# A change to a kernel

A Trainium2 kernel in raw Bass for eight cores. Each change is traced through the code before it is run; then its result is given, and at the end why.

## The inputs

From the reference program:

~~~python
D_MODEL = 2048
BATCH = 8
SEQ = 2048
DEPTH = 1
GRID_W = 64
Q_BLOCK = 128
A_HEADS = 8
A_HEAD_DIM = 64
A_V_DIM = 2 * A_HEAD_DIM
A_WIDTH = A_HEADS * A_V_DIM
B_HEADS = 8
B_KV_HEADS = 2
B_GROUP = B_HEADS // B_KV_HEADS
B_HEAD_DIM = 128
B_WIDTH = B_HEADS * B_HEAD_DIM
ROPE_SECTION = B_HEAD_DIM // 2
ROPE_THETA = 10000.0
N_BRANCHES = 2
IN_SIZES = (
    A_HEADS * 2 * A_HEAD_DIM,
    A_HEADS * 2 * A_HEAD_DIM,
    A_WIDTH,
    A_WIDTH,
    B_HEADS * B_HEAD_DIM,
    B_KV_HEADS * B_HEAD_DIM,
    B_KV_HEADS * B_HEAD_DIM,
    B_WIDTH,
    N_BRANCHES * D_MODEL,
)
IN_COLS = sum(IN_SIZES)
NORM_EPS = 1e-6
def setup_inputs(seed: int = 0) -> dict:
    key = jax.random.key(seed)
    ks = jax.random.split(key, 16)
    f32 = jnp.float32
    def gain(k, n):
        return (jnp.ones((DEPTH, n), f32) + 0.01 * jax.random.normal(k, (DEPTH, n), f32))
    return {
        "x": jax.random.normal(ks[0], (BATCH, SEQ, D_MODEL), f32),
        "norm_g": gain(ks[1], D_MODEL),
        "w_in": jax.random.normal(ks[2], (DEPTH, D_MODEL, IN_COLS), f32) * D_MODEL ** -0.5,
        "a_lambda_q1": 0.1 * jax.random.normal(ks[3], (DEPTH, A_HEAD_DIM), f32),
        "a_lambda_k1": 0.1 * jax.random.normal(ks[4], (DEPTH, A_HEAD_DIM), f32),
        "a_lambda_q2": 0.1 * jax.random.normal(ks[5], (DEPTH, A_HEAD_DIM), f32),
        "a_lambda_k2": 0.1 * jax.random.normal(ks[6], (DEPTH, A_HEAD_DIM), f32),
        "a_subln_g": gain(ks[7], A_V_DIM),
        "b_qnorm_g": gain(ks[8], B_HEAD_DIM),
        "b_knorm_g": gain(ks[9], B_HEAD_DIM),
        "w_proj_a": jax.random.normal(ks[10], (DEPTH, A_WIDTH, D_MODEL), f32) * A_WIDTH ** -0.5,
        "w_proj_b": jax.random.normal(ks[11], (DEPTH, B_WIDTH, D_MODEL), f32) * B_WIDTH ** -0.5,
        "w_out": jax.random.normal(ks[12], (DEPTH, D_MODEL, D_MODEL), f32) * D_MODEL ** -0.5,
        "final_g": jnp.ones((D_MODEL,), f32) + 0.01 * jax.random.normal(ks[13], (D_MODEL,), f32),
    }
~~~

## The kernel

This version passes the check below. Parts that the changes do not touch are left out, as marked.

~~~python
import math
from contextlib import ExitStack
import numpy as np
import concourse.bass as bass
import concourse.mybir as mybir
from concourse.bass_utils import run_bass_kernel_spmd
F32 = mybir.dt.float32
BF16 = mybir.dt.bfloat16
U8 = mybir.dt.uint8
AF = mybir.ActivationFunctionType
ALU = mybir.AluOpType
AX = mybir.AxisListType
S = 2048
D = 2048
KC = 16
NB = 16
BS = 512
TB = 4
HS = 1024
INC = 10752
OFF_AQ, OFF_AK, OFF_AV, OFF_AG = 0, 1024, 2048, 3072
OFF_BQ, OFF_BK, OFF_BV, OFF_BG, OFF_GM = 4096, 5120, 5376, 5632, 6656
EPS = 1e-6
GRID_W = 64
NROW = BS // GRID_W
LAM_INIT = 0.8 - 0.6 * math.exp(0.0)
NW = 5
NDELTA = (2 * S - 128 - 512) // 128 + 1
SCRB = 54784
SEMS = ("sm", "xt", "pj", "vt", "sc", "pv", "ep", "nr", "gt", "ot",
        "xb", "pa", "ex", "er", "nm", "sg", "rn",
        "ut", "pd", "vv", "st", "eo", "ro", "mg", "rs", "fo",
        "dc0", "dcid", "dx0", "dx1", "dabt", "dbm", "daug", "dqx", "dkx", "drope",
        "dwout", "dfg", "do0", "do1") + tuple(f"dw{i}" for i in range(NW))
class Counts:
    def __init__(self, sems, known):
        self.sems = sems
        self.total = {}
        self.value = {}
        self.known = known
    def up(self, name, key, by=1):
        self.total[name] = self.total.get(name, 0) + by
        self.value[(name, key)] = self.total[name]
        return self.sems[name], by
    def of(self, name, key):
        return self.sems[name], (self.known[(name, key)] if self.known else 1)
class Eng:
    def __init__(self, eng):
        self.eng = eng
        self.seen = {}
    def wait_ge(self, sem, value):
        if self.seen.get(id(sem), 0) < value:
            self.seen[id(sem)] = value
            self.eng.wait_ge(sem, value)
def weight_order():
    out = []
    for h in range(8):
        out += [("A", h, x) for x in "qkvg"]
    for gk in range(2):
        out += [("B", gk, "k"), ("B", gk, "v")]
        for hq in range(4):
            out += [("B", gk * 4 + hq, "q"), ("B", gk * 4 + hq, "g")]
    for half in range(2):
        for c in range(16):
            out += [("E", half, c, x) for x in "abyz"]
    return out
def program(nc, known):
    def din(name, shape):
        return nc.dram_tensor(name, list(shape), F32, kind="ExternalInput").ap()
    x_d = din("x", [S, D])
    win_d = din("w_in", [D, INC])
    wpa_d = din("w_proj_a", [1024, D])
    wpb_d = din("w_proj_b", [1024, D])
    wout_d = din("w_out", [D, D])
    pcol_d = din("pcol", [128, 19])
    lamv_d = din("lamv", [128, 256])
    fg_d = din("fgb", [128, D])
    cid_d = din("cident", [128, 384])
    cbias_d = din("cbias", [128, 2 * 896])
    abt_d = din("abt", [128, 8 * NDELTA])
    qaug_d = din("qaug", [128, S])
    kaug_d = din("kaug", [128, S])
    crope_d = din("crope", [128, 256])
    out_d = nc.dram_tensor("out", [S, D], F32, kind="ExternalOutput").ap()
    stack = ExitStack()
    sems = {n: stack.enter_context(nc.semaphore("s_" + n)) for n in SEMS}
    C = Counts(sems, known)
    up, of = C.up, C.of
    def sb(name, shape, dt):
        return nc.alloc_sbuf_tensor(name, list(shape), dt).ap()
    uT = sb("uT", [128, KC * S], BF16)
    uT3 = uT.rearrange("p (k s) -> p k s", k=KC)
    oag = sb("oag", [128, 8 * S], BF16)
    oag3 = oag.rearrange("p (k s) -> p k s", k=8)
    obg = sb("obg", [128, 8 * S], BF16)
    obg3 = obg.rearrange("p (k s) -> p k s", k=8)
    wsl = sb("wsl", [128, NW * KC * 128], BF16)
    wsl4 = wsl.rearrange("p (n k c) -> p n k c", n=NW, k=KC)
    CID = sb("cid", [128, 384], BF16)
    ident = CID[:, 0:128]
    ones = CID[:, 128:256]
    swapm = CID[:, 256:384]
    PCOL = sb("pcol_s", [128, 19], F32)
    LAMV = sb("lamv_s", [128, 256], F32)
    SMALL = sb("small", [128, 64], F32)
    SSQ = sb("ssq", [128, 4 * NB], F32)
    LPROD = sb("lprod", [128, 128], F32)
    SCR = sb("scr", [128, SCRB], U8)
    gcol = PCOL[:, 0:16]
    sub_col = PCOL[:, 16:17]
    gains = {"q": PCOL[:, 17:18], "k": PCOL[:, 18:19]}
    prod, ev, lam = SMALL[:, 0:2], SMALL[:, 2:4], SMALL[:, 4:5]
    neglam, sub08 = SMALL[:, 5:6], SMALL[:, 6:7]
    PSA = nc.alloc_psum_tensor("psA", [128, 2048], F32).ap()
    PSB = nc.alloc_psum_tensor("psB", [128, 2048], F32).ap()
    PS = [(PSA if j < 4 else PSB)[:, (j % 4) * 512:(j % 4 + 1) * 512] for j in range(8)]
    def ps_bf(j):
        return PS[j][:, 0:256].bitcast(BF16)
    def pair(b):
        return PSA[:, b * 512:(b + 2) * 512]
    place = [0]
    def carve(nbytes, dt):
        ap = SCR[:, place[0]:place[0] + nbytes]
        place[0] += (nbytes + 31) // 32 * 32
        assert place[0] <= SCRB
        return ap.bitcast(dt)
    xs = [carve(D * 4, F32) for _ in range(2)]
    xb = [carve(D * 2, BF16) for _ in range(2)]
    junk = carve(D * 2, BF16)
    place[0] = 0
    QX = [carve(S * 2, BF16) for _ in range(2)]
    KX = [carve(S * 2, BF16) for _ in range(2)]
    vvA = carve(S * 2, BF16)
    sgA = carve(S * 2, BF16)
    Bm = carve(2 * 896 * 2, BF16)
    ABT = carve(8 * NDELTA * 4, F32)
    PPA = [carve(2 * BS * 2, BF16) for _ in range(2)]
    off_T = place[0]
    T = [carve(BS * 4, F32) for _ in range(8)]
# ... lines 140 to 142 left out
    SQ = SCR[:, off_T:off_T + S * 2].bitcast(BF16)
    SK = SCR[:, off_T + 4096:off_T + 4096 + S * 2].bitcast(BF16)
# ... lines 145 to 151 left out
    ROPE = carve(256 * 4, F32)
    rope3 = ROPE.rearrange("p (a b) -> p a b", a=4)
    PPB = [carve(2 * BS * 2, BF16) for _ in range(2)]
# ... lines 155 to 158 left out
    rsB = [carve(BS * 4, F32) for _ in range(2)]
# ... lines 160 to 170 left out
    FG = wsl[:, 0:2 * D].bitcast(F32)
    JK = wsl[:, 2 * D:3 * D]
    worder = weight_order()
    wslot = {k: i % NW for i, k in enumerate(worder)}
    def wo(kc):
        return (oag3 if kc < 8 else obg3)[:, kc % 8, :]
    TILES = [(qb, kb) for qb in range(TB) for kb in range(NB)]
    heads_b = [(gk, gk * 4 + hq, hq == 0) for gk in range(2) for hq in range(4)]
    def tensor_program(eng):
        pe = Eng(eng)
        g = [0]
        freed = {}
        def bank():
            j = g[0] % 2
            g[0] += 1
            if j in freed:
                pe.wait_ge(*of(*freed[j]))
            return j
        def proj(name, sem, tb, freed_by):
            j = bank()
            pe.wait_ge(*of("dw%d" % wslot[name], name))
            pe.wait_ge(*of("ut", (tb * 4 + 3, 3)))
            for kc in range(KC):
                r = eng.matmul(PS[j][:, :], lhsT=wsl4[:, wslot[name], kc, :],
                               rhs=uT3[:, kc, tb * BS:(tb + 1) * BS], start=(kc == 0), stop=(kc == KC - 1))
            r.then_inc(*up(sem, (name, tb)))
            freed[j] = freed_by
            return j
        pe.wait_ge(*of("dcid", 0))
        for nb in range(NB):
            pe.wait_ge(*of("xb", nb))
            for g4 in range(4):
                j = bank()
                for i in range(4):
                    kc = g4 * 4 + i
                    r = eng.transpose(ps_bf(j)[:, i * 128:(i + 1) * 128], xb[nb % 2][:, kc * 128:(kc + 1) * 128], ident)
                r.then_inc(*up("xt", (nb, g4)))
                freed[j] = ("ut", (nb, g4))
        for h in range(8):
            if h:
                pe.wait_ge(*of("er", (h - 1, 3)))
            for x, sem in (("q", "pa"), ("k", "pd"), ("v", "pa")):
                for tb in range(TB):
                    proj(("A", h, x), "pj", tb, (sem, (("A", h, x), tb)))
            for tb in range(TB):
                j = bank()
                pe.wait_ge(*of("pa", (("A", h, "v"), tb)))
                for i in range(4):
                    t0 = tb * BS + i * 128
# ... lines 220 to 222 left out
            for tb in range(TB):
                proj(("A", h, "g"), "pj", tb, ("sg", (("A", h, "g"), tb)))
            pe.wait_ge(*of("dqx", h))
            pe.wait_ge(*of("dkx", h))
            pe.wait_ge(*of("dbm", 0))
            pe.wait_ge(*of("vv", ("A", h, TB - 1)))
            pe.wait_ge(*of("sg", (("A", h, "g"), TB - 1)))
            npair = [0]
            pair_user = {}
            def next_pair():
                p = npair[0] % 2
                npair[0] += 1
                if p in pair_user:
                    pe.wait_ge(*of(*pair_user[p]))
                return p, (2, 3) if p == 0 else (0, 1)
# ... lines 238 to 251 left out
            def pvsm(i, qb, kb):
                pe.wait_ge(*of("ex", ("A", h, i)))
                if kb == 0 and (h or qb):
                    pe.wait_ge(*of("eo", (h, qb - 1) if qb else (h - 1, 3)))
                    pe.wait_ge(*of("ep", (h, qb - 1) if qb else (h - 1, 3)))
                for m in range(2):
                    p_ap = PPA[i % 2][:, m * BS:(m + 1) * BS]
                    eng.matmul(PS[4 + m][:, :], lhsT=vvA[:, kb * 128:(kb + 1) * 128], rhs=p_ap,
                               start=(kb == 0), stop=(kb == NB - 1))
                    r = eng.matmul(PS[6 + m][:, :], lhsT=ones, rhs=p_ap, start=(kb == 0), stop=(kb == NB - 1))
                r.then_inc(*up("pv", ("A", h, i)))
            def epi2(qb):
                p, banks = next_pair()
                pe.wait_ge(*of("st", (h, qb)))
                eng.matmul(PS[banks[0]][:, :], lhsT=ones, rhs=sqA, start=True, stop=True).then_inc(*up("nr", ("A", h, qb)))
                pair_user[p] = ("er", (h, qb))
# ... lines 268 to 279 left out
            def normrope(name):
                for tb in range(TB):
                    proj(name, "pj", tb, ("rn", (name, tb)))
                    pe.wait_ge(*of("st", (name, tb)))
                    if (name, tb) != (("B", 0, "k"), 0):
                        pe.wait_ge(*of("ro", nr_before[0]))
                        pe.wait_ge(*of("rs", nr_before[0]))
                    if tb == 0 and h:
                        pe.wait_ge(*of("ex", ("B", h - 1, 31)))
                    eng.matmul(PS[2][:, :], lhsT=ones, rhs=sqB[tb % 2], start=True, stop=True)
                    eng.matmul(PS[3][:, :], lhsT=swapm, rhs=kp[tb % 2], start=True, stop=True).then_inc(*up("nr", (name, tb)))
                    nr_before[0] = (name, tb)
# ... lines 292 to 337 left out
        for half in range(2):
            for c in range(16):
                for tb in range(2):
# ... lines 341 to 345 left out
                    elif n == 0:
                        pe.wait_ge(*of("ex", ("B", 7, 31)))
                        pe.wait_ge(*of("eo", ("B", 7, 3)))
                    b0 = 4 * (n % 2)
# ... lines 350 to 376 left out
    def scalar_program(eng):
        act = Eng(eng)
        act.wait_ge(*of("sm", "prod"))
        eng.activation(out=ev, in_=prod, func=AF.Exp).then_inc(*up("er", "ev"))
        for nb in range(NB):
            ss, ln, rr = (SSQ[:, k * NB + nb:k * NB + nb + 1] for k in range(3))
            act.wait_ge(*of("dx%d" % (nb % 2), nb))
            if nb:
                act.wait_ge(*of("nm", (nb - 1, 0)))
            eng.activation(out=junk, in_=xs[nb % 2], func=AF.Square, accum_out=ss).then_inc(*up("nm", (nb, 0)))
            act.wait_ge(*of("nm", (nb, 0)))
            eng.activation(out=ln, in_=ss, func=AF.Ln, scale=1.0 / D, bias=EPS).then_inc(*up("nm", (nb, 1)))
            act.wait_ge(*of("nm", (nb, 1)))
            eng.activation(out=rr, in_=ln, func=AF.Exp, scale=-0.5).then_inc(*up("nm", (nb, 2)))
            act.wait_ge(*of("nm", (nb, 2)))
            if nb >= 2:
                act.wait_ge(*of("xt", (nb - 2, 3)))
            eng.activation(out=xb[nb % 2], in_=xs[nb % 2], func=AF.Copy, scale=rr).then_inc(*up("xb", nb))
        def silu(name, em, sgx):
            for tb in range(TB):
                j = em[tb % 2]
                act.wait_ge(*of("pj", (name, tb)))
                if tb >= 2:
                    act.wait_ge(*of("sg", (name, tb - 2)))
                eng.activation(out=j, in_=PS[bank_of[(name, tb)]][:, :], func=AF.Exp, scale=-1.0).then_inc(*up("nm", (name, tb, 0)))
                act.wait_ge(*of("nm", (name, tb, 0)))
                eng.activation(out=j, in_=j, func=AF.Ln, bias=1.0).then_inc(*up("nm", (name, tb, 1)))
                act.wait_ge(*of("nm", (name, tb, 1)))
                eng.activation(out=j, in_=j, func=AF.Exp, scale=-1.0).then_inc(*up("nm", (name, tb, 2)))
        act.wait_ge(*of("ut", (NB - 1, 3)))
        for h in range(8):
            if h:
                act.wait_ge(*of("dqx", h - 1))
                act.wait_ge(*of("ro", (h - 1, 3)))
            for tb in range(TB):
                act.wait_ge(*of("pj", (("A", h, "q"), tb)))
                eng.activation(out=SQ[:, tb * BS:(tb + 1) * BS], in_=PS[bank_of[(("A", h, "q"), tb)]][:, :], func=AF.Copy,
                               scale=float(2.0 ** (h - 2))).then_inc(*up("pa", (("A", h, "q"), tb)))
            for tb in range(TB):
                act.wait_ge(*of("pj", (("A", h, "v"), tb)))
                eng.activation(out=vTA[:, tb * BS:(tb + 1) * BS], in_=PS[bank_of[(("A", h, "v"), tb)]][:, :],
                               func=AF.Copy).then_inc(*up("pa", (("A", h, "v"), tb)))
            silu(("A", h, "g"), emA, sgA)
            act.wait_ge(*of("dabt", 0))
            def exps(i, qb, kb):
                delta = qb * BS - kb * 128
                acol = h * NDELTA + (delta + S - 128) // 128
                b0 = pair_of[("A", h, i)]
                act.wait_ge(*of("sc", ("A", h, i)))
                if i >= 2:
                    act.wait_ge(*of("pv", ("A", h, i - 2)))
                eng.activation(out=PPA[i % 2], in_=pair(b0), func=AF.Exp, scale=float(2.0 ** (-(h + 1))),
                               bias=ABT[:, acol:acol + 1]).then_inc(*up("ex", ("A", h, i)))
            def epi1(qb):
                act.wait_ge(*of("pv", ("A", h, qb * 16 + 15)))
                if qb:
                    act.wait_ge(*of("ro", (h, qb - 1)))
                act.wait_ge(*of("vt", ("A", h, TB - 1)))
                act.wait_ge(*of("dqx", h))
                for m, rr in ((0, r1A), (1, r2A)):
                    eng.activation(out=rr, in_=PS[6 + m][:, :], func=AF.Ln).then_inc(*up("ep", (h, qb) if m else (h, qb, 0)))
                    act.wait_ge(*of("ep", (h, qb) if m else (h, qb, 0)))
                    eng.activation(out=rr, in_=rr, func=AF.Exp, scale=-1.0).then_inc(*up("rs", (h, qb, m)))
            def epi2(qb):
                act.wait_ge(*of("nr", ("A", h, qb)))
                act.wait_ge(*of("vt", ("A", h, TB - 1)))
                eng.activation(out=rsA, in_=PS[pair_of[("An", h, qb)]][:, :], func=AF.Ln, scale=1.0 / 128,
                               bias=EPS).then_inc(*up("er", (h, qb)))
                act.wait_ge(*of("er", (h, qb)))
                eng.activation(out=rsA, in_=rsA, func=AF.Exp, scale=-0.5).then_inc(*up("rn", (h, qb)))
            for i, (qb, kb) in enumerate(TILES):
                exps(i, qb, kb)
# ... lines 449 to 455 left out
        for gk, h, first in heads_b:
            def normrope(name):
                for tb in range(TB):
                    act.wait_ge(*of("pj", (name, tb)))
                    if raw_before[tb % 2] is not None:
                        act.wait_ge(*of("st", raw_before[tb % 2]))
                    eng.activation(out=raw[tb % 2], in_=PS[bank_of[(name, tb)]][:, :], func=AF.Copy).then_inc(*up("rn", (name, tb)))
                    act.wait_ge(*of("nr", (name, tb)))
                    if raw_before[tb % 2] is not None:
                        act.wait_ge(*of("ro", raw_before[tb % 2]))
                    eng.activation(out=rsB[tb % 2], in_=PS[2][:, :], func=AF.Ln, scale=1.0 / 128, bias=EPS).then_inc(*up("rs", (name, tb)))
                    act.wait_ge(*of("rs", (name, tb)))
                    eng.activation(out=rsB[tb % 2], in_=rsB[tb % 2], func=AF.Exp, scale=-0.5).then_inc(*up("xb", (name, tb)))
                    raw_before[tb % 2] = (name, tb)
            if h == 0:
                raw_before = [None, None]
            if first:
                normrope(("B", gk, "k"))
                for tb in range(TB):
                    act.wait_ge(*of("pj", (("B", gk, "v"), tb)))
                    if gk:
                        act.wait_ge(*of("vt", ("B", gk - 1, tb)))
                    eng.activation(out=vTB[:, tb * BS:(tb + 1) * BS], in_=PS[bank_of[(("B", gk, "v"), tb)]][:, :],
                                   func=AF.Copy).then_inc(*up("pa", (("B", gk, "v"), tb)))
            normrope(("B", h, "q"))
            silu(("B", h, "g"), emB, sgB)
            for p in range(33):
                if p < 32:
# ... lines 484 to 486 left out
                    eng.activation(out=PPB[p % 2], in_=pair(2 if p % 2 == 0 else 0), func=AF.Exp,
                                   scale=128.0 ** -0.5).then_inc(*up("ex", ("B", h, p)))
                if p and p % 8 == 0:
                    qb = p // 8 - 1
                    act.wait_ge(*of("pv", ("B", h, p - 1)))
                    if h or qb:
                        act.wait_ge(*of("eo", ("B", h, qb - 1) if qb else ("B", h - 1, 3)))
                    eng.activation(out=r1B, in_=PS[6 + qb % 2][:, :], func=AF.Ln).then_inc(*up("ep", ("B", h, qb)))
                    act.wait_ge(*of("ep", ("B", h, qb)))
                    eng.activation(out=r1B, in_=r1B, func=AF.Exp, scale=-1.0).then_inc(*up("nm", ("B", h, qb)))
        act.wait_ge(*of("eo", ("B", 7, 3)))
        act.wait_ge(*of("pv", ("B", 7, 31)))
        for n in range(64):
# ... lines 500 to 503 left out
            act.wait_ge(*of("pj", (("E", half, c, "a"), tb)))
            eng.activation(out=sa[n % 2], in_=PS[b0][:, :], func=AF.Sigmoid).then_inc(*up("gt", (n, 0)))
            act.wait_ge(*of("pj", (("E", half, c, "b"), tb)))
            eng.activation(out=sbt[n % 2], in_=PS[b0 + 1][:, :], func=AF.Sigmoid).then_inc(*up("gt", n))
        act.wait_ge(*of("pj", (("E", 1, 15, "z"), 1)))
        for ts in range(NB):
            ss, ln, rr = (SSQ[:, k * NB + ts:k * NB + ts + 1] for k in (3, 1, 2))
            act.wait_ge(*of("fo", (ts, 3)))
            if ts:
                act.wait_ge(*of("nm", ("E", ts - 1, 0)))
            eng.activation(out=JK, in_=xh[ts % 2], func=AF.Square, accum_out=ss).then_inc(*up("nm", ("E", ts, 0)))
            act.wait_ge(*of("nm", ("E", ts, 0)))
            eng.activation(out=ln, in_=ss, func=AF.Ln, scale=1.0 / D, bias=EPS).then_inc(*up("nm", ("E", ts, 1)))
            act.wait_ge(*of("nm", ("E", ts, 1)))
            eng.activation(out=rr, in_=ln, func=AF.Exp, scale=-0.5).then_inc(*up("nm", ("E", ts, 2)))
    def vector_program(eng):
        dve = Eng(eng)
        dve.wait_ge(*of("dc0", 1))
        eng.tensor_tensor(out=LPROD[:, :], in0=LAMV[:, 0:128], in1=LAMV[:, 128:256], op=ALU.mult).then_inc(*up("sm", "lprod"))
        dve.wait_ge(*of("sm", "lprod"))
        eng.reduce_sum(out=prod, in_=LPROD.rearrange("p (a b) -> p a b", a=2), axis=AX.X).then_inc(*up("sm", "prod"))
        dve.wait_ge(*of("er", "ev"))
        eng.tensor_tensor(out=lam, in0=SMALL[:, 2:3], in1=SMALL[:, 3:4], op=ALU.subtract).then_inc(*up("sm", "lam"))
        dve.wait_ge(*of("sm", "lam"))
        eng.tensor_scalar(out=neglam, in0=lam, scalar1=LAM_INIT, scalar2=-1.0, op0=ALU.add, op1=ALU.mult).then_inc(*up("sm", "neglam"))
        eng.tensor_scalar(out=sub08, in0=sub_col, scalar1=1.0 - LAM_INIT, scalar2=None, op0=ALU.mult).then_inc(*up("sm", "sub08"))
        for nb in range(NB):
            for g4 in range(4):
                dve.wait_ge(*of("xt", (nb, g4)))
                eng.tensor_tensor(out=uT3[:, g4 * 4:(g4 + 1) * 4, nb * 128:(nb + 1) * 128],
                                  in0=ps_bf((nb * 4 + g4) % 2).rearrange("p (a b) -> p a b", a=4),
                                  in1=gcol[:, g4 * 4:(g4 + 1) * 4].unsqueeze(2).to_broadcast([128, 4, 128]),
                                  op=ALU.mult).then_inc(*up("ut", (nb, g4)))
        def silu(name, em, sgx):
            for tb in range(TB):
                dve.wait_ge(*of("nm", (name, tb, 2)))
                eng.tensor_tensor(out=sgx[:, tb * BS:(tb + 1) * BS], in0=PS[bank_of[(name, tb)]][:, :], in1=em[tb % 2],
                                  op=ALU.mult).then_inc(*up("sg", (name, tb)))
        dve.wait_ge(*of("sm", "sub08"))
        for h in range(8):
            if h:
                dve.wait_ge(*of("dkx", h - 1))
                dve.wait_ge(*of("ro", (h - 1, 3)))
            for tb in range(TB):
                dve.wait_ge(*of("pj", (("A", h, "k"), tb)))
                eng.tensor_copy(out=SK[:, tb * BS:(tb + 1) * BS],
                                in_=PS[bank_of[(("A", h, "k"), tb)]][:, :]).then_inc(*up("pd", (("A", h, "k"), tb)))
            for tb in range(TB):
                dve.wait_ge(*of("vt", ("A", h, tb)))
                eng.tensor_copy(out=vvA[:, tb * BS:(tb + 1) * BS], in_=ps_bf(bank_of[("A", h, tb)])).then_inc(*up("vv", ("A", h, tb)))
            silu(("A", h, "g"), emA, sgA)
            dve.wait_ge(*of("dkx", h))
            for qb in range(TB):
                dve.wait_ge(*of("pv", ("A", h, qb * 16 + 15)))
# ... lines 558 to 562 left out
                dve.wait_ge(*of("rs", (h, qb, 0)))
                eng.tensor_tensor(out=t1A, in0=t1A, in1=r1A, op=ALU.mult).then_inc(*up("fo", (h, qb, 1)))
                dve.wait_ge(*of("eo", (h, qb)))
                dve.wait_ge(*of("rs", (h, qb, 1)))
                eng.tensor_tensor(out=t2A, in0=t2A, in1=r2A, op=ALU.mult).then_inc(*up("fo", (h, qb, 2)))
                dve.wait_ge(*of("fo", (h, qb, 2)))
                eng.scalar_tensor_tensor(out=r1A, in0=t2A, scalar=neglam, in1=t1A, op0=ALU.mult,
                                         op1=ALU.add).then_inc(*up("fo", (h, qb, 3)))
                dve.wait_ge(*of("fo", (h, qb, 3)))
                eng.tensor_tensor(out=sqA, in0=r1A, in1=r1A, op=ALU.mult).then_inc(*up("st", (h, qb)))
                dve.wait_ge(*of("rn", (h, qb)))
                eng.tensor_tensor(out=t1A, in0=r1A, in1=rsA, op=ALU.mult).then_inc(*up("fo", (h, qb, 4)))
                dve.wait_ge(*of("fo", (h, qb, 4)))
                eng.scalar_tensor_tensor(out=oag3[:, h, qb * BS:(qb + 1) * BS], in0=t1A, scalar=sub08,
                                         in1=sgA[:, qb * BS:(qb + 1) * BS], op0=ALU.mult,
                                         op1=ALU.mult).then_inc(*up("ro", (h, qb)))
        dve.wait_ge(*of("ro", (7, 3)))
        dve.wait_ge(*of("drope", 0))
        for gk, h, first in heads_b:
            def normrope(name, dst):
                gain = gains[name[2]]
                for tb in range(TB):
                    s = tb % 2
                    dve.wait_ge(*of("rn", (name, tb)))
                    if nr_before[s] is not None:
                        dve.wait_ge(*of("nr", nr_before[s]))
                        dve.wait_ge(*of("ro", nr_before[s]))
                    eng.tensor_scalar(out=kp[s], in0=raw[s], scalar1=gain, scalar2=None, op0=ALU.mult).then_inc(*up("fo", (name, tb, 0)))
                    eng.tensor_tensor(out=sqB[s], in0=raw[s], in1=raw[s], op=ALU.mult).then_inc(*up("st", (name, tb)))
                    dve.wait_ge(*of("nr", (name, tb)))
                    dve.wait_ge(*of("fo", (name, tb, 0)))
# ... lines 594 to 596 left out
                    for half in range(2):
# ... lines 598 to 604 left out
                        eng.tensor_tensor(out=ra[ps_, :].rearrange("p (a b) -> p a b", b=64),
                                          in0=kp[s][ps_, :].rearrange("p (a b) -> p a b", b=64), in1=ct,
                                          op=ALU.mult).then_inc(*up("fo", (name, tb, 1 + 2 * half)))
                        eng.tensor_tensor(out=rb[ps_, :].rearrange("p (a b) -> p a b", b=64),
                                          in0=PS[3][ps_, :].rearrange("p (a b) -> p a b", b=64), in1=st,
                                          op=ALU.mult).then_inc(*up("fo", (name, tb, 2 + 2 * half)))
                    dve.wait_ge(*of("fo", (name, tb, 4)))
                    eng.tensor_tensor(out=ra, in0=ra, in1=rb, op=ALU.add).then_inc(*up("fo", (name, tb, 5)))
                    dve.wait_ge(*of("fo", (name, tb, 5)))
                    dve.wait_ge(*of("xb", (name, tb)))
                    eng.tensor_tensor(out=dst[:, tb * BS:(tb + 1) * BS], in0=ra, in1=rsB[s],
                                      op=ALU.mult).then_inc(*up("ro", (name, tb)))
                    nr_before[s] = (name, tb)
            if h == 0:
                nr_before = [None, None]
            if h:
                dve.wait_ge(*of("sc", ("B", h - 1, 31)))
            if first:
                normrope(("B", gk, "k"), kT)
                for tb in range(TB):
                    dve.wait_ge(*of("vt", ("B", gk, tb)))
                    eng.tensor_copy(out=vvB[:, tb * BS:(tb + 1) * BS], in_=ps_bf(bank_of[("B", gk, tb)])).then_inc(*up("vv", ("B", gk, tb)))
            normrope(("B", h, "q"), qT)
            silu(("B", h, "g"), emB, sgB)
            for qb in range(TB):
                dve.wait_ge(*of("pv", ("B", h, qb * 8 + 7)))
                dve.wait_ge(*of("nm", ("B", h, qb)))
                if h or qb:
                    dve.wait_ge(*of("eo", ("B", h, qb - 1) if qb else ("B", h - 1, 3)))
                eng.tensor_tensor(out=t1B, in0=PS[4 + qb % 2][:, :], in1=r1B, op=ALU.mult).then_inc(*up("fo", ("B", h, qb)))
                dve.wait_ge(*of("fo", ("B", h, qb)))
                eng.tensor_tensor(out=obg3[:, h, qb * BS:(qb + 1) * BS], in0=t1B, in1=sgB[:, qb * BS:(qb + 1) * BS],
                                  op=ALU.mult).then_inc(*up("eo", ("B", h, qb)))
        for n in range(64):
            half, c, tb = n // 32, n // 2 % 16, n % 2
            b0 = 4 * (n % 2)
            dve.wait_ge(*of("gt", n))
            dve.wait_ge(*of("pj", (("E", half, c, "y"), tb)))
            eng.tensor_tensor(out=sa[n % 2], in0=PS[b0 + 2][:, :], in1=sa[n % 2], op=ALU.mult).then_inc(*up("fo", ("E", n, 0)))
            dve.wait_ge(*of("pj", (("E", half, c, "z"), tb)))
            eng.tensor_tensor(out=sbt[n % 2], in0=PS[b0 + 3][:, :], in1=sbt[n % 2], op=ALU.mult).then_inc(*up("fo", ("E", n, 1)))
            dve.wait_ge(*of("fo", ("E", n, 1)))
            dst = (mT0 if half == 0 else uT3)[:, c, tb * BS:(tb + 1) * BS]
            eng.tensor_tensor(out=dst, in0=sa[n % 2], in1=sbt[n % 2], op=ALU.add).then_inc(*up("mg", n))
        dve.wait_ge(*of("dfg", 0))
        for ts in range(NB):
            t = xh[ts % 2]
            dve.wait_ge(*of("dx%d" % (ts % 2), ("E", ts)))
            for q in range(4):
                dve.wait_ge(*of("ot", (ts, q)))
                eng.tensor_tensor(out=t[:, q * 512:(q + 1) * 512], in0=PS[4 * (ts % 2) + q][:, :], in1=t[:, q * 512:(q + 1) * 512],
                                  op=ALU.add).then_inc(*up("fo", (ts, q)))
            dve.wait_ge(*of("fo", (ts, 3)))
            dve.wait_ge(*of("nm", ("E", ts, 2)))
            eng.scalar_tensor_tensor(out=t, in0=t, scalar=SSQ[:, 2 * NB + ts:2 * NB + ts + 1], in1=FG, op0=ALU.mult,
                                     op1=ALU.mult).then_inc(*up("rs", ("E", ts)))
    def gpsimd_program(eng):
        pool = Eng(eng)
        eng.dma_start(out=CID[:, :], in_=cid_d[:, :]).then_inc(*up("dcid", 0, 16))
        def weights(i):
            name = worder[i]
            slot = i % NW
            if i >= NW:
                before = worder[i - NW]
                pool.wait_ge(*of("pj", (before, 1 if before[0] == "E" else TB - 1)))
            if name[0] == "E":
                c = name[2]
                col = {"a": OFF_GM, "b": OFF_GM + D, "y": 0, "z": 0}[name[3]] + c * 128
                src = {"a": win_d, "b": win_d, "y": wpa_d, "z": wpb_d}[name[3]][:, col:col + 128]
            else:
                col = {("A", "q"): OFF_AQ, ("A", "k"): OFF_AK, ("A", "v"): OFF_AV, ("A", "g"): OFF_AG,
                       ("B", "q"): OFF_BQ, ("B", "k"): OFF_BK, ("B", "v"): OFF_BV, ("B", "g"): OFF_BG}[(name[0], name[2])]
                col += name[1] * 128
                src = win_d[:, col:col + 128]
            kcn = 8 if name[0] == "E" and name[3] in "yz" else KC
            eng.dma_start(out=wsl4[:, slot, 0:kcn, :],
                          in_=src.rearrange("(k p) c -> p k c", p=128)).then_inc(*up("dw%d" % slot, name, 16))
        for i in range(NW):
            weights(i)
        pool.wait_ge(*of("ut", (NB - 1, 3)))
        pool.wait_ge(*of("xb", NB - 1))
        eng.dma_start(out=Bm, in_=cbias_d[:, :]).then_inc(*up("dbm", 0, 16))
        for m in range(2):
            eng.dma_start(out=QX[m], in_=qaug_d[:, :]).then_inc(*up("daug", ("q", m), 16))
            eng.dma_start(out=KX[m], in_=kaug_d[:, :]).then_inc(*up("daug", ("k", m), 16))
        for i in range(NW, len(worder)):
            weights(i)
        pool.wait_ge(*of("pj", (("E", 1, 15, "z"), 1)))
        for kc in range(KC):
            eng.dma_start(out=wo(kc), in_=wout_d[kc * 128:(kc + 1) * 128, :]).then_inc(*up("dwout", 0, 16))
    def sync_program(eng):
        sp = Eng(eng)
        eng.dma_start(out=PCOL[:, :], in_=pcol_d[:, :]).then_inc(*up("dc0", 0, 16))
        eng.dma_start(out=LAMV[:, :], in_=lamv_d[:, :]).then_inc(*up("dc0", 1, 16))
        for nb in range(NB):
            if nb >= 2:
                sp.wait_ge(*of("xb", nb - 2))
            eng.dma_start(out=xs[nb % 2], in_=x_d[nb * 128:(nb + 1) * 128, :]).then_inc(*up("dx%d" % (nb % 2), nb, 16))
        sp.wait_ge(*of("xb", NB - 1))
        sp.wait_ge(*of("xt", (NB - 1, 3)))
        eng.dma_start(out=ABT, in_=abt_d[:, :]).then_inc(*up("dabt", 0, 16))
        sp.wait_ge(*of("daug", ("k", 1)))
        for h in range(8):
            sp.wait_ge(*of("pa", (("A", h, "q"), TB - 1)))
            if h:
                sp.wait_ge(*of("sc", ("A", h - 1, 63)))
            eng.dma_start(out=QX[0][0:64, :], in_=SQ[0:64, :]).then_inc(*up("dqx", (h, 0), 16))
            eng.dma_start(out=QX[1][0:64, :], in_=SQ[64:128, :]).then_inc(*up("dqx", h, 16))
            sp.wait_ge(*of("pd", (("A", h, "k"), TB - 1)))
            eng.dma_start(out=KX[0][0:64, :], in_=SK[0:64, :]).then_inc(*up("dkx", (h, 0), 16))
            eng.dma_start(out=KX[1][0:64, :], in_=SK[64:128, :]).then_inc(*up("dkx", h, 16))
        sp.wait_ge(*of("ro", (7, 3)))
        sp.wait_ge(*of("nr", ("A", 7, 3)))
        eng.dma_start(out=ROPE, in_=crope_d[:, :]).then_inc(*up("drope", 0, 16))
        sp.wait_ge(*of("pj", (("E", 1, 15, "z"), 1)))
        eng.dma_start(out=FG, in_=fg_d[:, :]).then_inc(*up("dfg", 0, 16))
        sp.wait_ge(*of("mg", 63))
        for ts in range(NB):
            if ts >= 2:
                sp.wait_ge(*of("do%d" % (ts % 2), ts - 2))
            eng.dma_start(out=xh[ts % 2], in_=x_d[ts * 128:(ts + 1) * 128, :]).then_inc(*up("dx%d" % (ts % 2), ("E", ts), 16))
            if ts:
                sp.wait_ge(*of("rs", ("E", ts - 1)))
                eng.dma_start(out=out_d[(ts - 1) * 128:ts * 128, :], in_=xh[(ts - 1) % 2]).then_inc(*up("do%d" % ((ts - 1) % 2), ts - 1, 16))
        sp.wait_ge(*of("rs", ("E", 15)))
        eng.dma_start(out=out_d[15 * 128:16 * 128, :], in_=xh[1]).then_inc(*up("do1", 15, 16))
        sp.wait_ge(*of("do0", 14))
        sp.wait_ge(*of("do1", 15))
    bank_of, pair_of = {}, {}
    n = NB * 4
    for h in range(8):
        for x in "qkvtg":
            for tb in range(TB):
                bank_of[("A", h, tb) if x == "t" else (("A", h, x), tb)] = n % 2
                n += 1
        k = 0
        for i in range(64):
            pair_of[("A", h, i)] = 2 if k % 2 == 0 else 0
            k += 1
# ... lines 744 to 761 left out
def build_nc(s):
    assert s == S
    known = program(bass.Bass("TRN2", target_bir_lowering=False), None)
    nc = bass.Bass("TRN2", target_bir_lowering=False)
    program(nc, known)
    return nc
def make_consts(S):
    p = np.arange(128, dtype=np.float64)[:, None]
    ident = np.eye(128, dtype=np.float32)
    ones = np.ones((128, 128), np.float32)
    swap = np.zeros((128, 128), np.float32)
    for i in range(128):
        sec, r = divmod(i, 64)
        partner = sec * 64 + (r + 32) % 64
        swap[i, partner] = 1.0
    cident = np.concatenate([ident, ones, swap], axis=1).astype(np.float32)
    j = np.arange(512, dtype=np.float64)[None, :]
    B0 = (j - p)
    c = np.arange(896, dtype=np.float64)[None, :]
    Bm = np.abs(c - p - 384.0)
    Bhi = 256.0 * np.floor(Bm / 256.0)
    cbias = np.concatenate([-Bhi, -(Bm - Bhi)], axis=1).astype(np.float32)
    n = 32
    inv = (10000.0 ** (-np.arange(0, 64, 2, dtype=np.float32) / 64.0)).astype(np.float32)
    d = np.arange(64)
    invd = inv[d % 32]
    sign = np.where(d < 32, -1.0, 1.0).astype(np.float32)
    rows = np.arange(32, dtype=np.float32)
    cols = np.arange(64, dtype=np.float32)
    ang_r = (rows[None, :] * invd[:, None]).astype(np.float32)
    ang_c = (cols[None, :] * invd[:, None]).astype(np.float32)
    crope = np.zeros((128, 4, 64), np.float32)
    crope[0:64, 0, 0:32] = np.cos(ang_r)
    crope[0:64, 1, 0:32] = np.sin(ang_r) * sign[:, None]
    crope[64:128, 2, :] = np.cos(ang_c)
    crope[64:128, 3, :] = np.sin(ang_c) * sign[:, None]
    nd = (2 * S - 128 - 512) // 128 + 1
    abt = np.zeros((128, 8 * nd), np.float32)
    for h in range(8):
        slope = 2.0 ** (-(h + 1))
        for di in range(nd):
            delta = di * 128 - (S - 128)
            pp = np.arange(128, dtype=np.float64)
            if delta >= 128:
                abt[:, h * nd + di] = slope * (pp - delta)
            elif delta <= -512:
                abt[:, h * nd + di] = slope * (delta - pp)
    t = np.arange(S)
    jl = t % 512
    ja = (256 * (jl // 256)).astype(np.float32)
    jb = (jl % 256).astype(np.float32)
    qaug = np.zeros((128, S), np.float32)
    qaug[64], qaug[65] = ja, jb
    qaug[96], qaug[97] = -2.0 * ja, -2.0 * jb
    kaug = np.zeros((128, S), np.float32)
    kaug[64] = kaug[65] = kaug[96] = kaug[97] = 1.0
    return cident, cbias, crope.reshape(128, 256), abt, qaug, kaug
def make_in_maps(x, norm_g, w_in, a_lambda_q1, a_lambda_k1, a_lambda_q2, a_lambda_k2, a_subln_g, b_qnorm_g,
                 b_knorm_g, w_proj_a, w_proj_b, w_out, final_g, S):
    f = lambda a: np.ascontiguousarray(np.asarray(a, dtype=np.float32))
    cident, cbias, crope, abt, qaug, kaug = make_consts(S)
    pcol = np.zeros((128, 19), np.float32)
    pcol[:, 0:16] = f(norm_g).reshape(16, 128).T
    pcol[:, 16] = f(a_subln_g).reshape(128)
    pcol[:, 17] = f(b_qnorm_g).reshape(128)
    pcol[:, 18] = f(b_knorm_g).reshape(128)
    lamrow = np.concatenate([f(a_lambda_q1).reshape(64), f(a_lambda_q2).reshape(64),
                             f(a_lambda_k1).reshape(64), f(a_lambda_k2).reshape(64)])
    lamv = np.ascontiguousarray(np.broadcast_to(lamrow[None, :], (128, 256)))
    fgb = np.ascontiguousarray(np.broadcast_to(f(final_g).reshape(1, D), (128, D)))
    shared = {
        "w_in": f(w_in).reshape(D, INC), "w_proj_a": f(w_proj_a).reshape(1024, D),
        "w_proj_b": f(w_proj_b).reshape(1024, D), "w_out": f(w_out).reshape(D, D),
        "pcol": pcol, "lamv": lamv, "fgb": fgb, "cident": cident, "cbias": cbias, "crope": crope, "abt": abt, "qaug": qaug, "kaug": kaug,
    }
    xx = f(x)
    maps = []
    for b in range(xx.shape[0]):
        m = dict(shared)
        m["x"] = np.ascontiguousarray(xx[b])
        maps.append(m)
    return maps
_NC_CACHE = {}
def kernel(x, norm_g, w_in, a_lambda_q1, a_lambda_k1, a_lambda_q2, a_lambda_k2, a_subln_g, b_qnorm_g,
           b_knorm_g, w_proj_a, w_proj_b, w_out, final_g):
    x = np.asarray(x)
    B, S, _ = x.shape
    if S not in _NC_CACHE:
        _NC_CACHE[S] = build_nc(S)
    nc = _NC_CACHE[S]
    maps = make_in_maps(x, norm_g, w_in, a_lambda_q1, a_lambda_k1, a_lambda_q2, a_lambda_k2, a_subln_g,
                        b_qnorm_g, b_knorm_g, w_proj_a, w_proj_b, w_out, final_g, S)
    res = run_bass_kernel_spmd(nc, maps, core_ids=list(range(B)))
    out = np.stack([np.asarray(r["out"], dtype=np.float32) for r in res.results], axis=0)
    return out
~~~

## The check

Each version is built for the chip and then run in the instruction-level simulator with its race detector on. The run must end, and the outputs must be finite and agree with the reference within bounds. A version can fail by a data race, a semaphore race, a deadlock, NaN or inf, wrong values, a read of memory that it has not written, or a refusal by the build. The simulator fills memory that was never written with NaN and refuses most reads of bytes that still belong to an earlier tile.

## Change 1, to the kernel above

~~~diff
--- before.py
+++ after.py
@@ -30,7 +30,7 @@
 SEMS = ("sm", "xt", "pj", "vt", "sc", "pv", "ep", "nr", "gt", "ot",
         "xb", "pa", "ex", "er", "nm", "sg", "rn",
         "ut", "pd", "vv", "st", "eo", "ro", "mg", "rs", "fo",
-        "dc0", "dcid", "dx0", "dx1", "dabt", "dbm", "daug", "dqx", "dkx", "drope",
+        "dc0", "dcid", "dng", "dt0", "dt1", "dx0", "dx1", "dabt", "dbm", "daug", "dqx", "dkx", "drope",
         "dwout", "dfg", "do0", "do1") + tuple(f"dw{i}" for i in range(NW))
 class Counts:
     def __init__(self, sems, known):
@@ -72,9 +72,10 @@
     wpa_d = din("w_proj_a", [1024, D])
     wpb_d = din("w_proj_b", [1024, D])
     wout_d = din("w_out", [D, D])
-    pcol_d = din("pcol", [128, 19])
+    pcol_d = din("pcol", [128, 3])
     lamv_d = din("lamv", [128, 256])
     fg_d = din("fgb", [128, D])
+    ng_d = din("ngb", [128, D])
     cid_d = din("cident", [128, 384])
     cbias_d = din("cbias", [128, 2 * 896])
     abt_d = din("abt", [128, 8 * NDELTA])
@@ -100,15 +101,14 @@
     ident = CID[:, 0:128]
     ones = CID[:, 128:256]
     swapm = CID[:, 256:384]
-    PCOL = sb("pcol_s", [128, 19], F32)
+    PCOL = sb("pcol_s", [128, 3], F32)
     LAMV = sb("lamv_s", [128, 256], F32)
     SMALL = sb("small", [128, 64], F32)
     SSQ = sb("ssq", [128, 4 * NB], F32)
     LPROD = sb("lprod", [128, 128], F32)
     SCR = sb("scr", [128, SCRB], U8)
-    gcol = PCOL[:, 0:16]
-    sub_col = PCOL[:, 16:17]
-    gains = {"q": PCOL[:, 17:18], "k": PCOL[:, 18:19]}
+    sub_col = PCOL[:, 0:1]
+    gains = {"q": PCOL[:, 1:2], "k": PCOL[:, 2:3]}
     prod, ev, lam = SMALL[:, 0:2], SMALL[:, 2:4], SMALL[:, 4:5]
     neglam, sub08 = SMALL[:, 5:6], SMALL[:, 6:7]
     PSA = nc.alloc_psum_tensor("psA", [128, 2048], F32).ap()
@@ -127,6 +127,7 @@
     xs = [carve(D * 4, F32) for _ in range(2)]
     xb = [carve(D * 2, BF16) for _ in range(2)]
     junk = carve(D * 2, BF16)
+    NG = carve(D * 4, F32)
     place[0] = 0
     QX = [carve(S * 2, BF16) for _ in range(2)]
     KX = [carve(S * 2, BF16) for _ in range(2)]
@@ -189,7 +190,8 @@
         def proj(name, sem, tb, freed_by):
             j = bank()
             pe.wait_ge(*of("dw%d" % wslot[name], name))
-            pe.wait_ge(*of("ut", (tb * 4 + 3, 3)))
+            pe.wait_ge(*of("dt0", tb * 4 + 2))
+            pe.wait_ge(*of("dt1", tb * 4 + 3))
             for kc in range(KC):
                 r = eng.matmul(PS[j][:, :], lhsT=wsl4[:, wslot[name], kc, :],
                                rhs=uT3[:, kc, tb * BS:(tb + 1) * BS], start=(kc == 0), stop=(kc == KC - 1))
@@ -197,15 +199,6 @@
             freed[j] = freed_by
             return j
         pe.wait_ge(*of("dcid", 0))
-        for nb in range(NB):
-            pe.wait_ge(*of("xb", nb))
-            for g4 in range(4):
-                j = bank()
-                for i in range(4):
-                    kc = g4 * 4 + i
-                    r = eng.transpose(ps_bf(j)[:, i * 128:(i + 1) * 128], xb[nb % 2][:, kc * 128:(kc + 1) * 128], ident)
-                r.then_inc(*up("xt", (nb, g4)))
-                freed[j] = ("ut", (nb, g4))
         for h in range(8):
             if h:
                 pe.wait_ge(*of("er", (h - 1, 3)))
@@ -388,10 +381,6 @@
             eng.activation(out=ln, in_=ss, func=AF.Ln, scale=1.0 / D, bias=EPS).then_inc(*up("nm", (nb, 1)))
             act.wait_ge(*of("nm", (nb, 1)))
             eng.activation(out=rr, in_=ln, func=AF.Exp, scale=-0.5).then_inc(*up("nm", (nb, 2)))
-            act.wait_ge(*of("nm", (nb, 2)))
-            if nb >= 2:
-                act.wait_ge(*of("xt", (nb - 2, 3)))
-            eng.activation(out=xb[nb % 2], in_=xs[nb % 2], func=AF.Copy, scale=rr).then_inc(*up("xb", nb))
         def silu(name, em, sgx):
             for tb in range(TB):
                 j = em[tb % 2]
@@ -403,7 +392,9 @@
                 eng.activation(out=j, in_=j, func=AF.Ln, bias=1.0).then_inc(*up("nm", (name, tb, 1)))
                 act.wait_ge(*of("nm", (name, tb, 1)))
                 eng.activation(out=j, in_=j, func=AF.Exp, scale=-1.0).then_inc(*up("nm", (name, tb, 2)))
-        act.wait_ge(*of("ut", (NB - 1, 3)))
+        act.wait_ge(*of("xb", NB - 1))
+        act.wait_ge(*of("dt0", NB - 2))
+        act.wait_ge(*of("dt1", NB - 1))
         for h in range(8):
             if h:
                 act.wait_ge(*of("dqx", h - 1))
@@ -527,19 +518,22 @@
         dve.wait_ge(*of("sm", "lam"))
         eng.tensor_scalar(out=neglam, in0=lam, scalar1=LAM_INIT, scalar2=-1.0, op0=ALU.add, op1=ALU.mult).then_inc(*up("sm", "neglam"))
         eng.tensor_scalar(out=sub08, in0=sub_col, scalar1=1.0 - LAM_INIT, scalar2=None, op0=ALU.mult).then_inc(*up("sm", "sub08"))
+        dve.wait_ge(*of("dng", 0))
         for nb in range(NB):
-            for g4 in range(4):
-                dve.wait_ge(*of("xt", (nb, g4)))
-                eng.tensor_tensor(out=uT3[:, g4 * 4:(g4 + 1) * 4, nb * 128:(nb + 1) * 128],
-                                  in0=ps_bf((nb * 4 + g4) % 2).rearrange("p (a b) -> p a b", a=4),
-                                  in1=gcol[:, g4 * 4:(g4 + 1) * 4].unsqueeze(2).to_broadcast([128, 4, 128]),
-                                  op=ALU.mult).then_inc(*up("ut", (nb, g4)))
+            dve.wait_ge(*of("dx%d" % (nb % 2), nb))
+            dve.wait_ge(*of("nm", (nb, 2)))
+            if nb >= 2:
+                dve.wait_ge(*of("dt%d" % (nb % 2), nb - 2))
+            eng.scalar_tensor_tensor(out=xb[nb % 2], in0=xs[nb % 2], scalar=SSQ[:, 2 * NB + nb:2 * NB + nb + 1], in1=NG,
+                                     op0=ALU.mult, op1=ALU.mult).then_inc(*up("xb", nb))
         def silu(name, em, sgx):
             for tb in range(TB):
                 dve.wait_ge(*of("nm", (name, tb, 2)))
                 eng.tensor_tensor(out=sgx[:, tb * BS:(tb + 1) * BS], in0=PS[bank_of[(name, tb)]][:, :], in1=em[tb % 2],
                                   op=ALU.mult).then_inc(*up("sg", (name, tb)))
         dve.wait_ge(*of("sm", "sub08"))
+        dve.wait_ge(*of("dt0", NB - 2))
+        dve.wait_ge(*of("dt1", NB - 1))
         for h in range(8):
             if h:
                 dve.wait_ge(*of("dkx", h - 1))
@@ -681,8 +675,9 @@
                           in_=src.rearrange("(k p) c -> p k c", p=128)).then_inc(*up("dw%d" % slot, name, 16))
         for i in range(NW):
             weights(i)
-        pool.wait_ge(*of("ut", (NB - 1, 3)))
         pool.wait_ge(*of("xb", NB - 1))
+        pool.wait_ge(*of("dt0", NB - 2))
+        pool.wait_ge(*of("dt1", NB - 1))
         eng.dma_start(out=Bm, in_=cbias_d[:, :]).then_inc(*up("dbm", 0, 16))
         for m in range(2):
             eng.dma_start(out=QX[m], in_=qaug_d[:, :]).then_inc(*up("daug", ("q", m), 16))
@@ -696,12 +691,16 @@
         sp = Eng(eng)
         eng.dma_start(out=PCOL[:, :], in_=pcol_d[:, :]).then_inc(*up("dc0", 0, 16))
         eng.dma_start(out=LAMV[:, :], in_=lamv_d[:, :]).then_inc(*up("dc0", 1, 16))
+        for nb in range(2):
+            eng.dma_start(out=xs[nb], in_=x_d[nb * 128:(nb + 1) * 128, :]).then_inc(*up("dx%d" % nb, nb, 16))
+        eng.dma_start(out=NG, in_=ng_d[:, :]).then_inc(*up("dng", 0, 16))
         for nb in range(NB):
-            if nb >= 2:
-                sp.wait_ge(*of("xb", nb - 2))
-            eng.dma_start(out=xs[nb % 2], in_=x_d[nb * 128:(nb + 1) * 128, :]).then_inc(*up("dx%d" % (nb % 2), nb, 16))
-        sp.wait_ge(*of("xb", NB - 1))
-        sp.wait_ge(*of("xt", (NB - 1, 3)))
+            sp.wait_ge(*of("xb", nb))
+            eng.dma_start_transpose(out=uT3[:, :, nb * 128:(nb + 1) * 128], in_=xb[nb % 2]).then_inc(*up("dt%d" % (nb % 2), nb, 16))
+            if nb + 2 < NB:
+                eng.dma_start(out=xs[nb % 2], in_=x_d[(nb + 2) * 128:(nb + 3) * 128, :]).then_inc(*up("dx%d" % (nb % 2), nb + 2, 16))
+        sp.wait_ge(*of("dt0", NB - 2))
+        sp.wait_ge(*of("dt1", NB - 1))
         eng.dma_start(out=ABT, in_=abt_d[:, :]).then_inc(*up("dabt", 0, 16))
         sp.wait_ge(*of("daug", ("k", 1)))
         for h in range(8):
@@ -731,7 +730,7 @@
         sp.wait_ge(*of("do0", 14))
         sp.wait_ge(*of("do1", 15))
     bank_of, pair_of = {}, {}
-    n = NB * 4
+    n = 0
     for h in range(8):
         for x in "qkvtg":
             for tb in range(TB):
@@ -820,19 +819,16 @@
                  b_knorm_g, w_proj_a, w_proj_b, w_out, final_g, S):
     f = lambda a: np.ascontiguousarray(np.asarray(a, dtype=np.float32))
     cident, cbias, crope, abt, qaug, kaug = make_consts(S)
-    pcol = np.zeros((128, 19), np.float32)
-    pcol[:, 0:16] = f(norm_g).reshape(16, 128).T
-    pcol[:, 16] = f(a_subln_g).reshape(128)
-    pcol[:, 17] = f(b_qnorm_g).reshape(128)
-    pcol[:, 18] = f(b_knorm_g).reshape(128)
+    pcol = np.stack([f(a_subln_g).reshape(128), f(b_qnorm_g).reshape(128), f(b_knorm_g).reshape(128)], axis=1)
     lamrow = np.concatenate([f(a_lambda_q1).reshape(64), f(a_lambda_q2).reshape(64),
                              f(a_lambda_k1).reshape(64), f(a_lambda_k2).reshape(64)])
     lamv = np.ascontiguousarray(np.broadcast_to(lamrow[None, :], (128, 256)))
+    ngb = np.ascontiguousarray(np.broadcast_to(f(norm_g).reshape(1, D), (128, D)))
     fgb = np.ascontiguousarray(np.broadcast_to(f(final_g).reshape(1, D), (128, D)))
     shared = {
         "w_in": f(w_in).reshape(D, INC), "w_proj_a": f(w_proj_a).reshape(1024, D),
         "w_proj_b": f(w_proj_b).reshape(1024, D), "w_out": f(w_out).reshape(D, D),
-        "pcol": pcol, "lamv": lamv, "fgb": fgb, "cident": cident, "cbias": cbias, "crope": crope, "abt": abt, "qaug": qaug, "kaug": kaug,
+        "pcol": pcol, "lamv": lamv, "fgb": fgb, "ngb": ngb, "cident": cident, "cbias": cbias, "crope": crope, "abt": abt, "qaug": qaug, "kaug": kaug,
     }
     xx = f(x)
     maps = []
~~~

### Trace

**Step 1. Hunks in order.**
- SEMS gains `dng`, `dt0`, `dt1`.
- `pcol` shrinks to [128, 3]; input `ngb` [128, 2048] is added; `gcol` goes; `sub_col` and `gains` become columns 0, 1, 2.
- `NG` (8192 bytes F32) is carved after `junk` in the first SCR layout.
- `proj` waits on `dt0`/`dt1` instead of `ut`; the PE transposes go, with `xt` increments and `freed` entries.
- ScalarE loses the `Copy` into `xb` and its `up("xb", nb)`; its later gate is `xb`, `dt0`, `dt1`.
- VectorE loses the `ut` writes and gains a `scalar_tensor_tensor` into `xb` with `up("xb", nb)`, plus a `dt` gate.
- Pool gate: `dt0`/`dt1` replace `ut`.
- SP: two loads of `xs`, a load of `NG`, then per block a transposing DMA into `uT3` and the next load.
- `bank_of` starts at n = 0.
- Host: `pcol` by stack, `ngb` broadcast.

**Step 2. Space and overlays.** First layout: 2 × 8192 + 2 × 4096 + 4096 + 8192 = 36864, below 54784. `NG` is bytes 28672 to 36864. NDELTA is 28, so in the second layout ABT is 28160–29056, PPA 29056–33152 and SQ starts at 33152. All three lie over NG. Does anything write there while VectorE still reads NG? SP issues ABT after `xb` 15 and both `dt` waits, and ScalarE writes SQ after `xb` NB-1. By intent the reads are finished then. Whether the waits mean what they say is a matter of counts, taken up below.

**Step 3. Host columns and the gain.** `PCOL[:, 0:1]` is a_subln_g, 1 is qnorm, 2 is knorm; the stack writes the same order. `gcol` had one user, the removed multiply. norm_g now multiplies along the free dim, where `NG` carries it in every partition. `dve.wait_ge(*of("dng", 0))` precedes the first read. Values agree.

**Step 4. The new VectorE instruction.** Inputs `xs` and `NG` are F32 in SBUF from partition 0, the scalar is an F32 [128, 1] column of SSQ, the output is BF16 in SBUF. All start in the same quadrant, so the two-input hang condition does not arise. The scalar comes from ScalarE's `rr`, waited by `nm (nb, 2)`; `xs` is waited by `dx`. Overwrite of `xb[nb % 2]` waits for `dt` of nb-2. No operand fault.

**Step 5. The transposing DMA.** It is issued from SP, reads BF16, writes SBUF, 128 partitions, with destination blocks 256 bytes long at 256-byte multiples. The Trainium skill's page on DMA permits transposes from SP or ACT, 2-byte data, an SBUF destination, and warns against two transposing streams; only SP transposes here. Destination [128, 16, 128] from [128, 2048] gives uT3[p, k, s] = xb[s, k·128 + p], the layout that `proj` reads. The Trainium skill does not say how the builder treats the three-dim destination; a small residual risk of refusal stays.

**Step 6. `dt` and `dx` in flight.** Block 2's transpose needs `xb` 2, whose VectorE instruction waits `dt0` for block 0. So two increments of one `dt` semaphore are not meant to be in flight together. `dx0` block 2 follows `xb` 0, which followed `dx0` block 0. In `proj`, tb = 0 waits `dt0` for block 2 and `dt1` for block 3; tb = 3 waits for 14 and 15. These cover the four blocks.

**Step 7. Banks.** Formerly 64 transposing groups preceded the projections; 64 is even, so parity was 0. PE's `g` now starts at 0 and `bank_of` at 0. They match, and a first use without `freed` needs no wait.

**Step 8. Who increments `xb`?** `Counts.up` gives each key the running total of the semaphore in the order the Python traces the code, not the order of execution. Before the change, every `xb` increment was on ScalarE: blocks 0–15 had values 1–16, then normrope's `up("xb", (name, tb))` had 17 onwards. Now blocks 0–15 are incremented in `vector_program`, while normrope's stay in `scalar_program`. Their trace order therefore fixes the numbers.

The lines that call the engine programs are left out (744 to 761). Do printed lines settle the order? `rs` is also shared: ScalarE increments it for `(h, qb, m)` 8 × 4 × 2 = 64 times and in normrope 40 times, while VectorE increments it for `("E", ts)` 16 times at the end. If VectorE were traced first, its E keys would be 1–16 and the first ScalarE key 17. VectorE's `dve.wait_ge(*of("rs", (h, qb, 0)))` at h = 0, qb = 0 would then want 17 when only that one increment could have come or shortly the second, and the run would stick. The version before the change passes, so ScalarE is traced before VectorE.

**Step 9. The numbers after the change.** ScalarE's `xb` ups come first: `k` for two gk × 4 = 8, `q` for 8 heads × 4 = 32, in total 40, values 1–40. VectorE's blocks then get 41 for block 0, 42 for block 1, up to 56 for block 15. `known` is taken from the same trace in the first pass, so the second pass uses these as thresholds. Each instruction still adds only 1 at run time.

**Step 10. The run by hand.** SP issues PCOL, LAMV, `xs[0]`, `xs[1]`, `NG`, then waits `xb` ≥ 41 for block 0. ScalarE does its three activations for blocks 0 and 1. VectorE does block 0 (`xb` = 1) and block 1 (`xb` = 2). For block 2, VectorE first waits `dx0` for the second load, which SP issues only after its `xb` wait. ScalarE at block 2 waits on the same `dx0`. PE, in its first `proj`, waits `dt0`, from transposes never issued. Pool, after five weight loads, waits `xb` ≥ 56. The other 40 increments are in ScalarE's normrope, behind the `xb` ≥ 56 gate and phase A. Nothing can raise `xb` above 2.

**Step 11. Could something else be met earlier?** Before the stall only two transposeless blocks run, with loads, activations and two multiplies, each ordered by `dx`, `dng` and `nm`. A mixed-producer complaint on `xb` would need ScalarE's increments to run; they never do.

**Step 12. Forecast.** Moving `up("xb", nb)` to VectorE while normrope keeps `xb` on ScalarE shifts the block thresholds to 41–56. The stall at SP's first `xb` wait is certain on every schedule, given the trace order that `rs` establishes. A build refusal of the transpose is a lesser possibility. The version is expected to deadlock.

Verdict before the run: it deadlocks (chance of passing: 4 in 100).

### Result

The version deadlocked.

~~~text
DeadlockException: Deadlock detected!
simulate(): machine quiescent with 5 timeline(s) still parked — deadlock:
  Core 0: ACT waits for SP, SP waits for ACT.
  Core 0: ACT is stuck at I-14502 (EventSemaphore, just before kernel.py:379): s_dx0 (Sem131) is 16 and must be >= 32. SP I-21433 (DMACopy, kernel.py:701) would add 16, but comes 2 instructions after I-21431, where SP is stuck; 14 more instructions would add to it.
  Core 0: SP is stuck at I-21431 (EventSemaphore, just before kernel.py:699): s_xb (Sem110) is 2 and must be >= 41. ACT I-16827 (Activation, kernel.py:459) would add 1, but comes 2325 instructions after I-14502, where ACT is stuck; 53 more instructions would add to it.
  Core 0: DVE is stuck at I-18687 (EventSemaphore, just before kernel.py:527): s_dx0 (Sem131) is 16 and must be >= 32. SP I-21433 (DMACopy, kernel.py:701) would add 16, but comes 2 instructions after I-21431, where SP is stuck; 14 more instructions would add to it.
  Core 0: PE is stuck at I-48 (EventSemaphore, just before kernel.py:196): s_dt0 (Sem129) is 0 and must be >= 32. SP I-21432 (DmaTransposeAnt, kernel.py:699) would add 16, but comes 1 instruction after I-21431, where SP is stuck; 7 more instructions would add to it.
  Core 0: PL is stuck at I-21049 (EventSemaphore, just before kernel.py:681): s_xb (Sem110) is 2 and must be >= 56. ACT I-16827 (Activation, kernel.py:459) would add 1, but comes 2325 instructions after I-14502, where ACT is stuck; 53 more instructions would add to it.
~~~

## Trying a fix

Steps 8 to 10 found it: s_xb stands at 2 after two VectorE multiplies, while SP wants 41 and Pool 56, because normrope's 40 ScalarE increments are numbered first. The block signals need a semaphore of their own; normrope's pair stays on `xb`.

~~~diff
--- before.py
+++ after.py
@@ -29,5 +29,5 @@
 SCRB = 54784
 SEMS = ("sm", "xt", "pj", "vt", "sc", "pv", "ep", "nr", "gt", "ot",
-        "xb", "pa", "ex", "er", "nm", "sg", "rn",
+        "xb", "xn", "pa", "ex", "er", "nm", "sg", "rn",
         "ut", "pd", "vv", "st", "eo", "ro", "mg", "rs", "fo",
         "dc0", "dcid", "dng", "dt0", "dt1", "dx0", "dx1", "dabt", "dbm", "daug", "dqx", "dkx", "drope",
@@ -393,5 +393,5 @@
                 act.wait_ge(*of("nm", (name, tb, 1)))
                 eng.activation(out=j, in_=j, func=AF.Exp, scale=-1.0).then_inc(*up("nm", (name, tb, 2)))
-        act.wait_ge(*of("xb", NB - 1))
+        act.wait_ge(*of("xn", NB - 1))
         act.wait_ge(*of("dt0", NB - 2))
         act.wait_ge(*of("dt1", NB - 1))
@@ -526,5 +526,5 @@
                 dve.wait_ge(*of("dt%d" % (nb % 2), nb - 2))
             eng.scalar_tensor_tensor(out=xb[nb % 2], in0=xs[nb % 2], scalar=SSQ[:, 2 * NB + nb:2 * NB + nb + 1], in1=NG,
-                                     op0=ALU.mult, op1=ALU.mult).then_inc(*up("xb", nb))
+                                     op0=ALU.mult, op1=ALU.mult).then_inc(*up("xn", nb))
         def silu(name, em, sgx):
             for tb in range(TB):
@@ -676,5 +676,5 @@
         for i in range(NW):
             weights(i)
-        pool.wait_ge(*of("xb", NB - 1))
+        pool.wait_ge(*of("xn", NB - 1))
         pool.wait_ge(*of("dt0", NB - 2))
         pool.wait_ge(*of("dt1", NB - 1))
@@ -696,5 +696,5 @@
         eng.dma_start(out=NG, in_=ng_d[:, :]).then_inc(*up("dng", 0, 16))
         for nb in range(NB):
-            sp.wait_ge(*of("xb", nb))
+            sp.wait_ge(*of("xn", nb))
             eng.dma_start_transpose(out=uT3[:, :, nb * 128:(nb + 1) * 128], in_=xb[nb % 2]).then_inc(*up("dt%d" % (nb % 2), nb, 16))
             if nb + 2 < NB:
~~~

Only VectorE increments `xn`, so blocks 0 to 15 get 1 to 16, and `xb` keeps 1 to 40 on ScalarE alone. SP can then issue each transpose and the load two blocks ahead. The `dt` waits cover the reuse of `xb` tiles and the overlays. One more semaphore fits well. The transposes never ran before, so their layout or a hidden race is the main risk, along with a left-out wait on a block key of `xb`. Chance of passing: 86 in 100.

The patched version passed the check.

The run confirms that the blocks' own semaphore clears the stall and that the transposes, never reached before, pass the build and the simulator; it was not run on a chip. The patch cures the fault: it adds no wait and gives up no overlap or part of the change. `rs` still has increments on both ScalarE and VectorE; its numbering works in this trace order, so it needs no mending here. `xt` and `ut` have no printed user left.

## Why change 1 failed

The rule comes from the code: `Counts.up` stores as each key's value the semaphore's running total in the order Python traces the engine programs, so a wait on a key asks for as many increments as were traced up to that key. It can be met only if at least that many can occur before the wait has to pass, and it stands for its key only if the key's own increment must be among them; the order among the counted increments does not matter otherwise.

In the earlier kernel ScalarE made all of the printed `xb` increments, blocks first, so trace order and run order agreed. The thresholds are built into the program, so a chip would hang as well (not run).

The trace in hindsight. The forecast was right. Step 8 decided it, with step 9's arithmetic and step 10's run by hand; these hold. Step 8 worked around the left-out call lines by the `rs` counts (64 and 40 on ScalarE, 16 on VectorE), an inference that the printed threshold confirms. Step 5's doubt about the three-dim transpose destination is settled for build and simulator: the instruction appears as `DmaTransposeAnt`, and the patched version, which keeps it, passes. That settles nothing about a chip.

To carry over. When an increment moves to another engine's program and the semaphore's thresholds are numbered by trace order, list every other increment of that name and recount each threshold against the increments that can, and those that must, have occurred at run time when its wait has to pass.
